# A change to a kernel

A Trainium2 kernel in Tile for eight cores. Each change is traced through the code before it is run; then its result is given, and at the end why.

## The inputs

From the reference program:

~~~python
D_MODEL = 2048
BATCH = 1
SEQ = 256
DEPTH = 1
GRID_W = 64
N_MEM = 256
NA_HEADS = 8
NA_HEAD_DIM = 128
NA_MAX_ROWS = 8
NA_COLS = 16
RET_HEADS = 8
RET_QK_DIM = 128
RET_V_DIM = 256
RET_CHUNK = 128
ROPE_BASE = 10000.0
XA_HEADS = 4
XA_HEAD_DIM = 256
D_FF = 4 * D_MODEL
N_BRANCH = 3
EPS = 1e-6
NA_W = NA_HEADS * NA_HEAD_DIM
RET_QK_W = RET_HEADS * RET_QK_DIM
RET_V_W = RET_HEADS * RET_V_DIM
XA_W = XA_HEADS * XA_HEAD_DIM
IN_SPLITS = (NA_W, NA_W, NA_W, RET_QK_W, RET_QK_W, RET_V_W, RET_V_W, XA_W, D_MODEL, D_MODEL, D_MODEL)
D_IN = sum(IN_SPLITS)
kernel_name = 'hybrid_na_retention_memxattn_encoder'
_drawn_inputs = setup_float32
def setup_float32(seed: int = 0) -> dict:
    key = jax.random.key(0)
    ks = jax.random.split(key, 24)
    f32 = jnp.float32
    def nrm(k, shape, scale):
        return jax.random.normal(k, shape, f32) * scale
    def gain(k, shape):
        return 1.0 + 0.02 * jax.random.normal(k, shape, f32)
    e = 5.0 + np.arange(RET_HEADS, dtype=np.float32)
    base_logit = jnp.asarray(np.log(np.power(2.0, e) - 1.0).astype(np.float32))
    return {
        'x': nrm(ks[0], (BATCH, SEQ, D_MODEL), 1.0),
        'mem': nrm(ks[1], (BATCH, N_MEM, D_MODEL), 1.0),
        'norm_mix_g': gain(ks[2], (DEPTH, D_MODEL)),
        'w_in': nrm(ks[3], (DEPTH, D_MODEL, D_IN), D_MODEL ** -0.5),
        'na_q_norm_g': gain(ks[4], (DEPTH, NA_HEAD_DIM)),
        'na_k_norm_g': gain(ks[5], (DEPTH, NA_HEAD_DIM)),
        'na_rpb': nrm(ks[6], (DEPTH, NA_HEADS, 2 * NA_MAX_ROWS - 1, 2 * NA_COLS - 1), 0.02),
        'ret_decay_logit_fwd': base_logit[None] + nrm(ks[7], (DEPTH, RET_HEADS), 0.01),
        'ret_decay_logit_bwd': base_logit[None] + nrm(ks[8], (DEPTH, RET_HEADS), 0.01),
        'ret_gn_g': gain(ks[9], (DEPTH, RET_V_W)),
        'mem_norm_g': gain(ks[10], (DEPTH, D_MODEL)),
        'w_mem_kv': nrm(ks[11], (DEPTH, D_MODEL, 2 * XA_W), D_MODEL ** -0.5),
        'xa_q_norm_g': gain(ks[12], (DEPTH, XA_HEAD_DIM)),
        'xa_k_norm_g': gain(ks[13], (DEPTH, XA_HEAD_DIM)),
        'w_br_na': nrm(ks[14], (DEPTH, NA_W, D_MODEL), NA_W ** -0.5),
        'w_br_ret': nrm(ks[15], (DEPTH, RET_V_W, D_MODEL), RET_V_W ** -0.5),
        'w_br_mem': nrm(ks[16], (DEPTH, XA_W, D_MODEL), XA_W ** -0.5),
        'w_out': nrm(ks[17], (DEPTH, D_MODEL, D_MODEL), D_MODEL ** -0.5),
        'norm_ffn_g': gain(ks[18], (DEPTH, D_MODEL)),
        'w_ff1': nrm(ks[19], (DEPTH, D_MODEL, D_FF), D_MODEL ** -0.5),
        'w_ff2': nrm(ks[20], (DEPTH, D_FF, D_MODEL), D_FF ** -0.5),
    }
def setup_float32(seed=0):
    import zlib
    import numpy as np
    out = dict(_drawn_inputs(seed))
    spreads = {}
    factors = {'norm_mix_g': 3.82,
     'na_q_norm_g': 113.234,
     'na_k_norm_g': 35.403,
     'na_rpb': 200.0,
     'ret_gn_g': 22.584,
     'mem_norm_g': 21.984,
     'xa_q_norm_g': 21.981,
     'xa_k_norm_g': 8.0,
     'norm_ffn_g': 12.071}
    for name, (base, spread) in spreads.items():
        noise = np.random.default_rng([zlib.crc32(name.encode()), seed]).standard_normal(out[name].shape)
        drawn = base * np.exp(spread * noise) if base else spread * noise
        out[name] = __import__('jax').numpy.asarray(drawn.astype(out[name].dtype))
    for name, factor in factors.items():
        out[name] = (out[name] * factor).astype(out[name].dtype)
    return out
def setup_inputs():
    return {k: jnp.asarray(v).astype(jnp.bfloat16) for k, v in setup_float32(0).items()}
~~~

## The kernel

This version passes the check below.

~~~python
import math
import numpy as np
from concourse import bass, mybir
F32 = mybir.dt.float32
BF16 = mybir.dt.bfloat16
ALU = mybir.AluOpType
ACTF = mybir.ActivationFunctionType
G8 = [list(range(8))]
ALL = ("core_a", "core_b", "hbm")
EPS = 1e-6
DEPTH = 5
def input_shard_spec():
    return {
        "na_rpb": (None, ALL, None, None),
        "ret_decay_logit_fwd": (None, ALL),
        "ret_decay_logit_bwd": (None, ALL),
        "ret_gn_g": (None, ALL),
        "w_br_na": (None, None, ALL),
        "w_br_ret": (None, None, ALL),
        "w_br_mem": (None, None, ALL),
        "w_out": (None, None, ALL),
        "norm_ffn_g": (None, ALL),
        "w_ff1": (None, None, ALL),
        "w_ff2": (None, ALL, None),
    }
def _tables():
    half = 64
    inv = np.power(np.float32(10000.0), -np.arange(half, dtype=np.float32) / half)
    ang = np.arange(256, dtype=np.float32)[None, :] * inv[:, None]
    cos = np.cos(ang).astype(np.float32)
    sin = np.sin(ang).astype(np.float32)
    cs = np.concatenate([cos, cos], 0)
    sn = np.concatenate([sin, -sin], 0)
    c = np.arange(64)
    start = np.clip(c - 8, 0, 48)
    ok = (c[None, :] >= start[:, None]) & (c[None, :] < start[:, None] + 16)
    m = np.where(ok, 0.0, -1e30).astype(np.float32)
    m = np.concatenate([m, m], 0)
    i = np.arange(256)[None, None, :]
    j = np.arange(128)[:, None, None] + 128 * np.arange(2)[None, :, None]
    d = (i - j).astype(np.float32).reshape(128, 512)
    p = np.arange(128)
    flip = np.zeros((128, 128), np.float32)
    flip[p, 64 * (p // 64) + 63 - p % 64] = 1.0
    return np.concatenate([cs, sn, m, np.eye(128, dtype=np.float32), flip], 1), d
def kernel(tc, ins, outs):
    nc = tc.nc
    out = outs[0]
    PE, DVE, ACT, POOL, SP = nc.tensor, nc.vector, nc.scalar, nc.gpsimd, nc.sync
    tabs, dist = _tables()
    tab_d = nc.inline_tensor(tabs)
    dist_d = nc.inline_tensor(dist)
    sid = nc.sync.partition_id()
    gid = nc.gpsimd.partition_id()
    with (
        tc.sbuf_pool(name="one", bufs=1) as P1,
        tc.sbuf_pool(name="wts", bufs=9) as WP,
        tc.sbuf_pool(name="b8", bufs=4) as B8,
        tc.sbuf_pool(name="b4", bufs=5) as B4,
        tc.sbuf_pool(name="tmp", bufs=1) as TP,
        tc.psum_pool(name="mm", bufs=5) as MM,
        tc.psum_pool(name="aux", bufs=3) as AUX,
    ):
        issued = []
        def wdma(o, i):
            inst = SP.dma_start(out=o, in_=i)
            if len(issued) >= DEPTH:
                tc.add_manual_dep(
                    inst.ins,
                    issued[-DEPTH].ins.name,
                    mybir.DependencyInfo(mybir.DependencyClass.Sync, mybir.DependencyReason.DATA),
                    reason="queue depth",
                )
            issued.append(inst)
            return inst
        def mm_ps(shape):
            return MM.tile(shape, F32, name="mmps", tag="mm")
        def aux_ps(shape, dt=F32):
            return AUX.tile(shape, dt, name="auxps", tag="aux")
        xt = B8.tile([128, 2, 2048], BF16, name="xt", tag="b8")
        mt = B8.tile([128, 2, 2048], BF16, name="mt", tag="b8")
        xr = ins["x"][0].rearrange("(a p) f -> p a f", p=128)
        mr = ins["mem"][0].rearrange("(a p) f -> p a f", p=128)
        for a in range(2):
            for h in range(2):
                wdma(xt[:, a, h * 1024:(h + 1) * 1024], xr[:, a, h * 1024:(h + 1) * 1024])
        gvec = P1.tile([43, 128], BF16, name="gvec")
        rows = [("norm_mix_g", 16), ("mem_norm_g", 16), ("norm_ffn_g", 2), ("ret_gn_g", 2), ("na_q_norm_g", 1),
                ("na_k_norm_g", 1), ("xa_q_norm_g", 2), ("xa_k_norm_g", 2)]
        off, gcol = {}, 0
        for n, r in rows:
            ACT.dma_start(out=gvec[gcol:gcol + r, :], in_=ins[n][0].rearrange("(r p) -> r p", p=128))
            off[n] = gcol
            gcol += r
        tab = P1.tile([128, 832], F32, name="tab")
        POOL.dma_start(out=tab[:], in_=tab_d[:, :])
        dst = P1.tile([128, 512], F32, name="dst")
        POOL.dma_start(out=dst[:], in_=dist_d[:, :])
        lg0 = P1.tile([128, 2], BF16, name="lg0")
        for i, n in enumerate(("ret_decay_logit_fwd", "ret_decay_logit_bwd")):
            ACT.dma_start(out=lg0[:, i:i + 1], in_=ins[n][0:1, 0:1].to_broadcast([128, 1]))
        bias = P1.tile([128, 2, 4, 64], BF16, name="bias")
        rpb = ins["na_rpb"]
        for r in range(4):
            src = bass.AP(rpb, (7 - r) * 31 + 15 - 63, [[1, 64], [31, 4], [1, 64]])
            ACT.dma_start(out=bias[(r % 2) * 64:(r % 2) * 64 + 64, r // 2], in_=src)
        xo = P1.tile([128, 2, 256], BF16, name="xo")
        ident = P1.tile([128, 128], BF16, name="ident")
        POOL.tensor_copy(out=ident[:], in_=tab[:, 576:704])
        identf = tab[:, 576:704]
        ones = P1.tile([128, 128], BF16, name="ones")
        POOL.memset(ones[:], 1.0 / 128)
        onesf = P1.tile([128, 128], F32, name="onesf")
        POOL.memset(onesf[:], 1.0)
        one1 = P1.tile([128, 1], BF16, name="one1")
        POOL.memset(one1[:], 1.0)
        epsc = P1.tile([128, 1], F32, name="epsc")
        POOL.memset(epsc[:], EPS)
        def rsqrt(o, i, scale):
            ACT.activation(out=o, in_=i, func=ACTF.Ln, scale=scale, bias=epsc[:])
            ACT.activation(out=o, in_=o, func=ACTF.Exp, scale=-0.5)
        lgt = P1.tile([128, 2], F32, name="lgt")
        lg = P1.tile([128, 2], F32, name="lg")
        DVE.scalar_tensor_tensor(out=lgt[:], in0=lg0[:], scalar=-1.0, in1=lg0[:], op0=ALU.mult, op1=ALU.min)
        ACT.activation(out=lgt[:], in_=lgt[:], func=ACTF.Exp)
        ACT.activation(out=lgt[:], in_=lgt[:], func=ACTF.Ln, bias=1.0)
        DVE.scalar_tensor_tensor(out=lg[:], in0=lg0[:], scalar=0.0, in1=lgt[:], op0=ALU.min, op1=ALU.subtract)
        winr = ins["w_in"][0].rearrange("(k p) c -> p k c", p=128)
        def wtile(parts, dst4=None):
            pass
        def load_cols(t, srcs):
            for q in range(4):
                for o, s in srcs:
                    wdma(o(t)[:, q * 4:(q + 1) * 4], s[:, q * 4:(q + 1) * 4])
        def w256(src):
            t = WP.tile([128, 16, 256], BF16, name="w", tag="w")
            load_cols(t, [(lambda t: t, src)])
            return t
        def w128x2(s0, s1):
            t = WP.tile([128, 2, 16, 128], BF16, name="w", tag="w")
            for j, s in enumerate((s0, s1)):
                for q in range(2):
                    wdma(t[:, j, q * 8:(q + 1) * 8], s[:, q * 8:(q + 1) * 8])
            return t
        def col(base, n, idx=None):
            return winr[:, :, bass.ds((sid if idx is None else idx) * n + base, n)]
        pair = sid // 2
        w_rqk = w128x2(col(3072, 128), col(4096, 128))
        w_rv = w256(col(5120, 256))
        w_naqk = w128x2(col(0, 128), col(1024, 128))
        w_nav = WP.tile([128, 16, 128], BF16, name="w", tag="w")
        for q in range(2):
            wdma(w_nav[:, q * 8:(q + 1) * 8], col(2048, 128)[:, q * 8:(q + 1) * 8])
        for a in range(2):
            wdma(mt[:, a], mr[:, a])
        w_xq = w256(col(9216, 256, pair))
        wmr = ins["w_mem_kv"][0].rearrange("(k p) c -> p k c", p=128)
        w_mk = w256(wmr[:, :, bass.ds(pair * 256, 256)])
        w_mv = w256(wmr[:, :, bass.ds(pair * 256 + 1024, 256)])
        w_rg = w256(col(7168, 256))
        wdma(xo[:], ins["x"][0].rearrange("(a p) f -> p a f", p=128)[:, :, bass.ds(sid * 256, 256)])
        w_g = [w256(col(10240 + 2048 * b, 256)) for b in (0, 2, 1)]
        w_bnm = WP.tile([128, 16, 256], BF16, name="w", tag="w")
        for j, n in enumerate(("w_br_na", "w_br_mem")):
            r = ins[n][0].rearrange("(k p) c -> p k c", p=128)
            for q in range(2):
                wdma(w_bnm[:, j * 8 + q * 4:j * 8 + q * 4 + 4], r[:, q * 4:q * 4 + 4])
        w_bret = w256(ins["w_br_ret"][0].rearrange("(k p) c -> p k c", p=128))
        w_o = w256(ins["w_out"][0].rearrange("(k p) c -> p k c", p=128))
        f1r = ins["w_ff1"][0].rearrange("(k p) c -> p k c", p=128)
        w_f1 = [w256(f1r[:, :, j * 256:(j + 1) * 256]) for j in range(4)]
        f2r = ins["w_ff2"][0].rearrange("(k p) c -> p k c", p=128)
        w_f2 = []
        for j in range(4):
            t = WP.tile([128, 2, 2048], BF16, name="w", tag="w")
            for q in range(4):
                wdma(t[:, q // 2, (q % 2) * 1024:(q % 2 + 1) * 1024],
                     f2r[:, 2 * j + q // 2, (q % 2) * 1024:(q % 2 + 1) * 1024])
            w_f2.append(t)
        gps = aux_ps([128, 43], BF16)
        PE.transpose(gps[:, 0:gcol], gvec[0:gcol, :], ident[0:gcol, 0:gcol])
        g = P1.tile([128, 43], F32, name="g")
        DVE.tensor_copy(out=g[:, 0:gcol], in_=gps[:, 0:gcol])
        gq = P1.tile([128, 4], F32, name="gq")
        o = off["na_q_norm_g"]
        DVE.tensor_scalar(out=gq[:, 0:1], in0=g[:, o:o + 1], scalar1=128 ** -0.5, scalar2=None, op0=ALU.mult)
        o = off["xa_q_norm_g"]
        DVE.tensor_scalar(out=gq[:, 1:3], in0=g[:, o:o + 2], scalar1=256 ** -0.5, scalar2=None, op0=ALU.mult)
        def prep(src, gname, name):
            hT = B8.tile([128, 16, 256], BF16, name=name + "T", tag="b8")
            ss = P1.tile([128, 2], F32, name=name + "ss")
            rc = P1.tile([128, 2], F32, name=name + "rc")
            rb = P1.tile([128, 256], F32, name=name + "rb")
            junk = B4.tile([128, 2048], BF16, name="junk", tag="b4")
            for a in range(2):
                ACT.activation(out=junk[:], in_=src[:, a], func=ACTF.Square, accum_out=ss[:, a:a + 1])
            go = off[gname]
            for k4 in range(4):
                ps = MM.tile([128, 4, 256], BF16, name="tps", tag="mm")
                for kk in range(4):
                    for a in range(2):
                        k = k4 * 4 + kk
                        PE.transpose(ps[:, kk, a * 128:(a + 1) * 128], src[:, a, k * 128:(k + 1) * 128], ident[:])
                DVE.tensor_tensor(
                    out=hT[:, k4 * 4:(k4 + 1) * 4], in0=ps[:],
                    in1=g[:, go + k4 * 4:go + (k4 + 1) * 4].unsqueeze(2).to_broadcast([128, 4, 256]), op=ALU.mult)
            rsqrt(rc[:], ss[:], 1.0 / 2048)
            dg = TP.tile([128, 2, 128], F32, name="dg")
            rps = aux_ps([128, 256])
            for a in range(2):
                DVE.tensor_scalar(out=dg[:, a], in0=identf, scalar1=rc[:, a:a + 1], scalar2=None, op0=ALU.mult)
                PE.matmul(rps[:, a * 128:(a + 1) * 128], lhsT=onesf[:], rhs=dg[:, a], start=True, stop=True)
            ACT.copy(out=rb[:], in_=rps[:])
            return hT, rc, rb
        hT, rc, rb = prep(xt, "norm_mix_g", "h")
        cosr = P1.tile([128, 256], F32, name="cosr")
        sinr = P1.tile([128, 256], F32, name="sinr")
        POOL.tensor_tensor(out=cosr[:], in0=tab[:, 0:256], in1=rb[:], op=ALU.mult)
        POOL.tensor_tensor(out=sinr[:], in0=tab[:, 256:512], in1=rb[:], op=ALU.mult)
        hq = B4.tile([128, 16, 128], BF16, name="hq", tag="b4")
        rbq = P1.tile([128, 128], F32, name="rbq")
        qoff = (gid % 2) * 128
        POOL.tensor_copy(out=hq[:], in_=hT[:, :, bass.ds(qoff, 128)])
        POOL.tensor_copy(out=rbq[:], in_=rb[:, bass.ds(qoff, 128)])
        dtab = P1.tile([128, 512], F32, name="dtab")
        da = TP.tile([128, 512], F32, name="da")
        POOL.tensor_scalar(out=da[:], in0=dst[:], scalar1=0.0, scalar2=lg[:, 0:1], op0=ALU.max, op1=ALU.mult)
        db = TP.tile([128, 512], F32, name="db")
        POOL.tensor_scalar(out=db[:], in0=dst[:], scalar1=0.0, scalar2=lg[:, 1:2], op0=ALU.min, op1=ALU.mult)
        POOL.tensor_tensor(out=da[:], in0=da[:], in1=db[:], op=ALU.subtract)
        ACT.activation(out=dtab[:], in_=da[:], func=ACTF.Exp)
        bm = P1.tile([128, 2, 4, 64], F32, name="bm")
        flip = P1.tile([128, 128], BF16, name="flip")
        POOL.tensor_copy(out=flip[:], in_=tab[:, 704:832])
        bps = aux_ps([128, 2, 4, 64])
        PE.matmul(bps[:], lhsT=flip[:], rhs=bias[:], start=True, stop=True)
        for b in range(2):
            DVE.tensor_tensor(out=bm[:, b], in0=bps[:, b],
                              in1=tab[:, 512:576].unsqueeze(1).to_broadcast([128, 4, 64]), op=ALU.add)
        def colT(ps, w, rhs):
            for k in range(16):
                PE.matmul(ps, lhsT=w(k), rhs=rhs(k), start=(k == 0), stop=(k == 15))
        def rope(j):
            ps = mm_ps([128, 256])
            colT(ps[:], lambda k: w_rqk[:, j, k], lambda k: hT[:, k])
            a = TP.tile([128, 256], F32, name="ropa")
            b = TP.tile([128, 256], F32, name="ropb")
            r = P1.tile([128, 256], BF16, name=f"rope{j}")
            DVE.tensor_tensor(out=a[:], in0=ps[:], in1=cosr[:], op=ALU.mult)
            DVE.tensor_tensor(out=b[0:64], in0=ps[64:128], in1=sinr[64:128], op=ALU.mult)
            DVE.tensor_tensor(out=b[64:128], in0=ps[0:64], in1=sinr[0:64], op=ALU.mult)
            POOL.tensor_tensor(out=r[:], in0=a[:], in1=b[:], op=ALU.add)
            return r
        def rows_proj(w, src, r, n, name):
            t = P1.tile([128, 2, n], BF16, name=name)
            for a in range(2):
                ps = mm_ps([128, n])
                for k in range(16):
                    PE.matmul(ps[:], lhsT=src[:, k, a * 128:(a + 1) * 128], rhs=w[:, k], start=(k == 0), stop=(k == 15))
                ACT.activation(out=t[:, a], in_=ps[:], func=ACTF.Copy, scale=r[:, a:a + 1])
            return t
        rq = rope(0)
        rk = rope(1)
        rv = rows_proj(w_rv, hT, rc, 256, "rv")
        def normed(zs, n, parts, gcols, name, dt):
            sq = TP.tile([128, 512], BF16, name="sq")
            sqv = sq[:, 0:parts * n].rearrange("p (a n) -> p a n", a=parts)
            ACT.activation(out=sqv, in_=zs, func=ACTF.Square)
            ps = aux_ps([128, n])
            for i in range(parts):
                PE.matmul(ps[:], lhsT=ones[:], rhs=sqv[:, i], start=(i == 0), stop=(i == parts - 1))
            r = TP.tile([128, 256], F32, name="nr")
            rsqrt(r[:, 0:n], ps[:], 1.0 / parts)
            t = P1.tile([128, parts, n], dt, name=name)
            for i in range(parts):
                DVE.scalar_tensor_tensor(out=t[:, i], in0=zs[:, i], scalar=gcols(i), in1=r[:, 0:n], op0=ALU.mult,
                                         op1=ALU.mult)
            return t
        def na_vec(j, gc, name):
            ps = mm_ps([128, 256])
            colT(ps[:], lambda k: w_naqk[:, j, k], lambda k: hT[:, k])
            z = TP.tile([128, 1, 256], F32, name="naz")
            DVE.tensor_tensor(out=z[:, 0], in0=ps[:], in1=rb[:], op=ALU.mult)
            return normed(z[:], 256, 1, gc, name, BF16)
        naq = na_vec(0, lambda i: gq[:, 0:1], "naq")
        nko = off["na_k_norm_g"]
        nak = na_vec(1, lambda i: g[:, nko:nko + 1], "nak")
        nav = rows_proj(w_nav, hT, rc, 128, "nav")
        sps = aux_ps([128, 2, 256])
        for j in range(2):
            PE.matmul(sps[:, j], lhsT=rk[:, j * 128:(j + 1) * 128], rhs=rq[:], start=True, stop=True)
        sT = P1.tile([128, 2, 256], BF16, name="sT")
        DVE.scalar_tensor_tensor(out=sT[:], in0=sps[:], scalar=128 ** -0.5,
                                 in1=dtab[:].rearrange("p (a n) -> p a n", a=2), op0=ALU.mult, op1=ALU.mult)
        ops = aux_ps([128, 2, 256])
        for e in range(2):
            for j in range(2):
                PE.matmul(ops[:, e], lhsT=rv[:, j, e * 128:(e + 1) * 128], rhs=sT[:, j], start=(j == 0), stop=(j == 1))
        of = P1.tile([128, 2, 256], F32, name="of")
        ob = P1.tile([128, 2, 256], BF16, name="ob")
        ACT.copy(out=ob[:], in_=ops[:])
        DVE.tensor_copy(out=of[:], in_=ops[:])
        mps = aux_ps([128, 256])
        for e in range(2):
            PE.matmul(mps[:], lhsT=ones[:], rhs=ob[:, e], start=(e == 0), stop=(e == 1))
        ot = P1.tile([128, 2, 256], F32, name="ot")
        for e in range(2):
            DVE.scalar_tensor_tensor(out=ot[:, e], in0=mps[:], scalar=-0.5, in1=of[:, e], op0=ALU.mult, op1=ALU.add)
        osq = P1.tile([128, 2, 256], BF16, name="osq")
        ACT.activation(out=osq[:], in_=ot[:], func=ACTF.Square)
        vps = aux_ps([128, 256])
        for e in range(2):
            PE.matmul(vps[:], lhsT=ones[:], rhs=osq[:, e], start=(e == 0), stop=(e == 1))
        gr = P1.tile([128, 256], F32, name="gr")
        rsqrt(gr[:], vps[:], 0.5)
        POOL.tensor_tensor(out=ot[:], in0=ot[:], in1=gr[:].unsqueeze(1).to_broadcast([128, 2, 256]), op=ALU.mult)
        def softmaxT(s, nb, name):
            nm = TP.tile([128, 2], F32, name="nm")
            DVE.tensor_reduce(out=nm[:, 0:nb], in_=s, axis=mybir.AxisListType.X, op=ALU.max, negate=True)
            p = TP.tile([128, 2, 256], BF16, name="p")
            sm = TP.tile([128, 2], F32, name="sm")
            for b in range(nb):
                ACT.activation(out=p[:, b], in_=s[:, b], func=ACTF.Exp, bias=nm[:, b:b + 1], accum_out=sm[:, b:b + 1])
            DVE.reciprocal(out=sm[:, 0:nb], in_=sm[:, 0:nb])
            for b in range(nb):
                DVE.tensor_scalar(out=p[:, b], in0=p[:, b], scalar1=sm[:, b:b + 1], scalar2=None, op0=ALU.mult)
            tp = aux_ps([128, 2, nb * 128], BF16)
            for b in range(nb):
                for kb in range(2):
                    PE.transpose(tp[:, kb, b * 128:(b + 1) * 128], p[:, b, kb * 128:(kb + 1) * 128], ident[:])
            pT = P1.tile([128, 2, nb * 128], BF16, name=name)
            ACT.copy(out=pT[:], in_=tp[:])
            return pT
        nps = aux_ps([128, 2, 256])
        for b in range(2):
            PE.matmul(nps[:, b], lhsT=naq[:, 0, b * 128:(b + 1) * 128], rhs=nak[:, 0], start=True, stop=True)
        ns = P1.tile([128, 2, 256], F32, name="ns")
        DVE.tensor_tensor(out=ns[:], in0=nps[:], in1=bm[:].rearrange("p a r c -> p a (r c)"), op=ALU.add)
        npT = softmaxT(ns[:], 2, "npT")
        nops = aux_ps([128, 256])
        for kb in range(2):
            PE.matmul(nops[:], lhsT=nav[:, kb], rhs=npT[:, kb], start=(kb == 0), stop=(kb == 1))
        o_na = P1.tile([128, 256], BF16, name="o_na")
        ACT.copy(out=o_na[:], in_=nops[:])
        def gather(dst_t, src_t, pat):
            with tc.collective(replica_groups=G8, shared_outs=[dst_t], sems=1) as cc:
                (recv,) = cc.sems
                inc = cc.remote_dma_broadcast_einops(dst_t, src_t, remote_sem=recv, repeat=pat)
                cc.wait_inc(recv, inc, acquire=[dst_t])
        a_na = B4.tile([128, 8, 256], BF16, name="a_na", tag="b4")
        gather(a_na[:], o_na[:], "R p f -> S p R f")
        mT, mc, mb = prep(mt, "mem_norm_g", "m")
        zx = P1.tile([128, 2, 128], F32, name="zx")
        xps = mm_ps([128, 2, 128])
        for b in range(2):
            colT(xps[:, b], lambda k: w_xq[:, k, b * 128:(b + 1) * 128], lambda k: hq[:, k])
        DVE.tensor_tensor(out=zx[:], in0=xps[:], in1=rbq[:].unsqueeze(1).to_broadcast([128, 2, 128]), op=ALU.mult)
        qx = normed(zx[:], 128, 2, lambda i: gq[:, 1 + i:2 + i], "qx", F32)
        zk = P1.tile([128, 2, 256], F32, name="zk")
        for b in range(2):
            kps = mm_ps([128, 256])
            colT(kps[:], lambda k: w_mk[:, k, b * 128:(b + 1) * 128], lambda k: mT[:, k])
            DVE.tensor_tensor(out=zk[:, b], in0=kps[:], in1=mb[:], op=ALU.mult)
        xko = off["xa_k_norm_g"]
        kx = normed(zk[:], 256, 2, lambda i: g[:, xko + i:xko + i + 1], "kx", F32)
        mv = rows_proj(w_mv, mT, mc, 256, "mv")
        xsp = aux_ps([128, 1, 256])
        for b in range(2):
            PE.matmul(xsp[:, 0], lhsT=qx[:, b], rhs=kx[:, b], start=(b == 0), stop=(b == 1))
        xpT = softmaxT(xsp[:], 1, "xpT")
        xop = aux_ps([128, 2, 128])
        for b in range(2):
            for kb in range(2):
                PE.matmul(xop[:, b], lhsT=mv[:, kb, b * 128:(b + 1) * 128], rhs=xpT[:, kb], start=(kb == 0),
                          stop=(kb == 1))
        o_mem = P1.tile([128, 2, 128], BF16, name="o_mem")
        ACT.copy(out=o_mem[:], in_=xop[:])
        a_mem = B4.tile([128, 8, 2, 128], BF16, name="a_mem", tag="b4")
        gather(a_mem[:], o_mem[:], "R p a f -> S p R a f")
        rgp = mm_ps([128, 2, 256])
        for e in range(2):
            colT(rgp[:, e], lambda k: w_rg[:, k, e * 128:(e + 1) * 128], lambda k: hT[:, k])
        zg = P1.tile([128, 2, 256], F32, name="zg")
        tg0 = P1.tile([128, 2, 256], F32, name="tg0")
        rb2 = rb[:].unsqueeze(1).to_broadcast([128, 2, 256])
        DVE.tensor_tensor(out=zg[:], in0=rgp[:], in1=rb2, op=ALU.mult)
        ACT.activation(out=tg0[:], in_=zg[:], func=ACTF.Exp, scale=-1.0)
        POOL.tensor_scalar(out=tg0[:], in0=tg0[:], scalar1=1.0, scalar2=None, op0=ALU.add)
        DVE.reciprocal(out=tg0[:], in_=tg0[:])
        POOL.tensor_tensor(out=zg[:], in0=tg0[:], in1=zg[:], op=ALU.mult)
        o_ret = P1.tile([128, 2, 256], BF16, name="o_ret")
        go = off["ret_gn_g"]
        for e in range(2):
            DVE.scalar_tensor_tensor(out=o_ret[:, e], in0=ot[:, e], scalar=g[:, go + e:go + e + 1], in1=zg[:, e], op0=ALU.mult,
                                     op1=ALU.mult)
        a_ret = B8.tile([128, 8, 2, 256], BF16, name="a_ret", tag="b8")
        gather(a_ret[:], o_ret[:], "R p a f -> S p R a f")
        tg = []
        for b in range(3):
            gp = mm_ps([128, 2, 256])
            for e in range(2):
                colT(gp[:, e], lambda k: w_g[b][:, k, e * 128:(e + 1) * 128], lambda k: hT[:, k])
            z = TP.tile([128, 2, 256], F32, name="gz")
            t = P1.tile([128, 2, 256], F32, name=f"tg{b + 1}")
            DVE.tensor_tensor(out=z[:], in0=gp[:], in1=rb2, op=ALU.mult)
            ACT.activation(out=t[:], in_=z[:], func=ACTF.Exp, scale=-1.0)
            POOL.tensor_scalar(out=t[:], in0=t[:], scalar1=1.0, scalar2=None, op0=ALU.add)
            DVE.reciprocal(out=t[:], in_=t[:])
            tg.append(t)
        xoT = P1.tile([128, 2, 256], F32, name="xoT")
        xops = aux_ps([128, 2, 256], BF16)
        for a in range(2):
            for e in range(2):
                PE.transpose(xops[:, e, a * 128:(a + 1) * 128], xo[:, a, e * 128:(e + 1) * 128], ident[:])
        ACT.copy(out=xoT[:], in_=xops[:])
        a_mg = []
        for h in range(2):
            hs = slice(h * 128, (h + 1) * 128)
            pn, pm, pr = mm_ps([128, 2, 128]), mm_ps([128, 2, 128]), mm_ps([128, 2, 128])
            for e in range(2):
                es = slice(e * 128, (e + 1) * 128)
                for k in range(8):
                    PE.matmul(pn[:, e], lhsT=w_bnm[:, k, es], rhs=a_na[:, k, hs], start=(k == 0), stop=(k == 7))
            for e in range(2):
                es = slice(e * 128, (e + 1) * 128)
                for k in range(8):
                    PE.matmul(pm[:, e], lhsT=w_bnm[:, 8 + k, es], rhs=a_mem[:, (k // 2) * 2 + h, k % 2],
                              start=(k == 0), stop=(k == 7))
            for e in range(2):
                es = slice(e * 128, (e + 1) * 128)
                for k in range(16):
                    PE.matmul(pr[:, e], lhsT=w_bret[:, k, es], rhs=a_ret[:, k // 2, k % 2, hs], start=(k == 0),
                              stop=(k == 15))
            m0 = TP.tile([128, 2, 128], F32, name="m0")
            m1 = TP.tile([128, 2, 128], F32, name="m1")
            m2 = TP.tile([128, 2, 128], F32, name="m2")
            mg = TP.tile([128, 2, 128], BF16, name="mg")
            for m, t, p in ((m0, tg[0], pn), (m1, tg[1], pm), (m2, tg[2], pr)):
                DVE.tensor_tensor(out=m[:], in0=t[:, :, hs], in1=p[:], op=ALU.mult)
                if m is m1:
                    DVE.tensor_tensor(out=m0[:], in0=m0[:], in1=m1[:], op=ALU.add)
            DVE.tensor_tensor(out=mg[:], in0=m0[:], in1=m2[:], op=ALU.add)
            am = B4.tile([128, 8, 2, 128], BF16, name=f"a_mg{h}", tag="b4")
            gather(am[:], mg[:], "R p a f -> S p R a f")
            a_mg.append(am)
        x1T = P1.tile([128, 2, 256], F32, name="x1T")
        fo = off["norm_ffn_g"]
        ssl = P1.tile([128, 2], F32, name="ssl")
        x1k = P1.tile([128, 2, 256], F32, name="x1k")
        a_x1 = []
        for h in range(2):
            hs = slice(h * 128, (h + 1) * 128)
            po = mm_ps([128, 2, 128])
            for e in range(2):
                for k in range(16):
                    PE.matmul(po[:, e], lhsT=w_o[:, k, e * 128:(e + 1) * 128], rhs=a_mg[h][:, k // 2, k % 2],
                              start=(k == 0), stop=(k == 15))
            xg = TP.tile([128, 2, 128], BF16, name="xg")
            DVE.tensor_tensor(out=x1T[:, :, hs], in0=po[:], in1=xoT[:, :, hs], op=ALU.add)
            for e in range(2):
                DVE.tensor_scalar(out=xg[:, e], in0=x1T[:, e, hs], scalar1=g[:, fo + e:fo + e + 1], scalar2=None,
                                  op0=ALU.mult)
            ax = B4.tile([128, 8, 2, 128], BF16, name=f"a_x1{h}", tag="b4")
            gather(ax[:], xg[:], "R p a f -> S p R a f")
            a_x1.append(ax)
            xs = TP.tile([128, 2, 128], BF16, name="xs")
            ACT.activation(out=xs[:], in_=x1T[:, :, hs], func=ACTF.Square)
            sp = aux_ps([128, 1])
            for e in range(2):
                PE.matmul(sp[:], lhsT=xs[:, e], rhs=one1[:], start=(e == 0), stop=(e == 1))
            DVE.tensor_copy(out=ssl[:, h:h + 1], in_=sp[:])
            xk = aux_ps([128, 256])
            for e in range(2):
                PE.transpose(xk[:, e * 128:(e + 1) * 128], x1T[:, e, hs], identf)
            ACT.copy(out=x1k[:, h], in_=xk[:])
        ssa = P1.tile([128, 8, 2], F32, name="ssa")
        gather(ssa[:], ssl[:], "R p f -> S p R f")
        r2 = P1.tile([128, 2], F32, name="r2")
        DVE.tensor_reduce(out=r2[:], in_=ssa[:].rearrange("p r h -> p h r"), axis=mybir.AxisListType.X, op=ALU.add)
        DVE.tensor_scalar(out=r2[:], in0=r2[:], scalar1=1.0 / 2048, scalar2=EPS, op0=ALU.mult, op1=ALU.add)
        DVE.reciprocal(out=r2[:], in_=r2[:])
        act = P1.tile([128, 2, 8, 128], BF16, name="act")
        for h in range(2):
            for b4 in range(2):
                fp = mm_ps([128, 4, 128])
                for bb in range(4):
                    b = b4 * 4 + bb
                    for k in range(16):
                        PE.matmul(fp[:, bb], lhsT=w_f1[b // 2][:, k, (b % 2) * 128:(b % 2 + 1) * 128],
                                  rhs=a_x1[h][:, k // 2, k % 2], start=(k == 0), stop=(k == 15))
                rl = TP.tile([128, 4, 128], F32, name="rl")
                ACT.activation(out=rl[:], in_=fp[:], func=ACTF.Relu)
                DVE.tensor_tensor(out=act[:, h, b4 * 4:(b4 + 1) * 4], in0=rl[:], in1=fp[:], op=ALU.mult)
        for h in range(2):
            part = B4.tile([128, 2048], BF16, name=f"part{h}", tag="b4")
            for c in range(4):
                yp = mm_ps([128, 512])
                for k in range(8):
                    PE.matmul(yp[:], lhsT=act[:, h, k], rhs=w_f2[k // 2][:, k % 2, c * 512:(c + 1) * 512],
                              start=(k == 0), stop=(k == 7))
                eng = ACT.copy if c % 2 else DVE.tensor_copy
                eng(out=part[:, c * 512:(c + 1) * 512], in_=yp[:])
            rs = B4.tile([128, 8, 256], BF16, name=f"rs{h}", tag="b4")
            with tc.collective(replica_groups=G8, shared_outs=[rs[:]], sems=1) as cc:
                (recv,) = cc.sems
                inc = cc.remote_dma_broadcast_einops(rs[:], part[:].rearrange("p (s f) -> p s f", s=8),
                                                     remote_sem=recv, rearrange="R p S f -> S p R f")
                cc.wait_inc(recv, inc, acquire=[rs[:]])
            yp = mm_ps([128, 256])
            for r in range(8):
                PE.matmul(yp[:], lhsT=ident[:], rhs=rs[:, r], start=(r == 0), stop=(r == 7))
            fin = P1.tile([128, 256], BF16, name=f"fin{h}")
            DVE.scalar_tensor_tensor(out=fin[:], in0=yp[:], scalar=r2[:, h:h + 1], in1=x1k[:, h], op0=ALU.mult,
                                     op1=ALU.add)
            fa = B4.tile([128, 8, 256], BF16, name=f"fa{h}", tag="b4")
            gather(fa[:], fin[:], "R p f -> S p R f")
            SP.dma_start(out=out[0, h * 128:(h + 1) * 128, :], in_=fa[:].rearrange("p r f -> p (r f)"))
~~~

## The check

Each version is built for the chip and then run in the instruction-level simulator with its race detector on. The run must end, and the outputs must be finite and agree with the reference within bounds. A version can fail by a data race, a semaphore race, a deadlock, NaN or inf, wrong values, a read of memory that it has not written, or a refusal by the build. The simulator fills memory that was never written with NaN and refuses most reads of bytes that still belong to an earlier tile. Tile gives a tile its slot at its first write; tiles of one tag take their slots in the order in which the code first writes them, while other ready work may be reordered; a deadlock over slots is found when the kernel is built. The race detector takes semaphore waits and drains, with what follows from them, as order. Queue order serves between TensorE's matmuls and transposes, except in the row-tile case below; on another engine it does not order a compute instruction's write after an earlier compute instruction's read, whatever the distance. It also counts as data races, when nothing orders them, two engines on one PSUM bank and 32-partition quadrant, reads included; two matmuls from different row tiles of one tiling mode into one bank and quadrant; and two Pool instructions in which different Q7 cores both read or both write the same 16 partitions, the cores being counted from each operand's start partition. A wait on an engine's compute instruction covers its earlier compute instructions. Most reads of SBUF or PSUM bytes last written under another tensor's name are refused, padding included.

## Change 1, to the kernel above

~~~diff
--- before.py
+++ after.py
@@ -1,4 +1,5 @@
 import math
+import ml_dtypes
 import numpy as np
 from concourse import bass, mybir
 F32 = mybir.dt.float32
@@ -36,25 +37,23 @@
     ok = (c[None, :] >= start[:, None]) & (c[None, :] < start[:, None] + 16)
     m = np.where(ok, 0.0, -1e30).astype(np.float32)
     m = np.concatenate([m, m], 0)
-    i = np.arange(256)[None, None, :]
-    j = np.arange(128)[:, None, None] + 128 * np.arange(2)[None, :, None]
-    d = (i - j).astype(np.float32).reshape(128, 512)
     p = np.arange(128)
     flip = np.zeros((128, 128), np.float32)
     flip[p, 64 * (p // 64) + 63 - p % 64] = 1.0
-    return np.concatenate([cs, sn, m, np.eye(128, dtype=np.float32), flip], 1), d
+    sq = np.concatenate([np.eye(128, dtype=np.float32), flip], 1).astype(ml_dtypes.bfloat16)
+    return np.concatenate([cs, sn, m], 1), sq
 def kernel(tc, ins, outs):
     nc = tc.nc
     out = outs[0]
     PE, DVE, ACT, POOL, SP = nc.tensor, nc.vector, nc.scalar, nc.gpsimd, nc.sync
-    tabs, dist = _tables()
+    tabs, perm = _tables()
     tab_d = nc.inline_tensor(tabs)
-    dist_d = nc.inline_tensor(dist)
+    perm_d = nc.inline_tensor(perm)
     sid = nc.sync.partition_id()
     gid = nc.gpsimd.partition_id()
     with (
         tc.sbuf_pool(name="one", bufs=1) as P1,
-        tc.sbuf_pool(name="wts", bufs=9) as WP,
+        tc.sbuf_pool(name="wts", bufs=12) as WP,
         tc.sbuf_pool(name="b8", bufs=4) as B8,
         tc.sbuf_pool(name="b4", bufs=5) as B4,
         tc.sbuf_pool(name="tmp", bufs=1) as TP,
@@ -84,6 +83,12 @@
         for a in range(2):
             for h in range(2):
                 wdma(xt[:, a, h * 1024:(h + 1) * 1024], xr[:, a, h * 1024:(h + 1) * 1024])
+        ACT.preload_act_table_set("natural_log_exp_and_others")
+        perm = P1.tile([128, 256], BF16, name="perm")
+        ACT.dma_start(out=perm[:], in_=perm_d[:, :])
+        ident, flip = perm[:, 0:128], perm[:, 128:256]
+        tab = P1.tile([128, 576], F32, name="tab")
+        ACT.dma_start(out=tab[:], in_=tab_d[:, :])
         gvec = P1.tile([43, 128], BF16, name="gvec")
         rows = [("norm_mix_g", 16), ("mem_norm_g", 16), ("norm_ffn_g", 2), ("ret_gn_g", 2), ("na_q_norm_g", 1),
                 ("na_k_norm_g", 1), ("xa_q_norm_g", 2), ("xa_k_norm_g", 2)]
@@ -92,10 +97,8 @@
             ACT.dma_start(out=gvec[gcol:gcol + r, :], in_=ins[n][0].rearrange("(r p) -> r p", p=128))
             off[n] = gcol
             gcol += r
-        tab = P1.tile([128, 832], F32, name="tab")
-        POOL.dma_start(out=tab[:], in_=tab_d[:, :])
-        dst = P1.tile([128, 512], F32, name="dst")
-        POOL.dma_start(out=dst[:], in_=dist_d[:, :])
+        dst = TP.tile([128, 2, 256], F32, name="f2a")
+        POOL.iota(dst[:], [[-128, 2], [1, 256]], base=0, channel_multiplier=-1, allow_small_or_imprecise_dtypes=True)
         lg0 = P1.tile([128, 2], BF16, name="lg0")
         for i, n in enumerate(("ret_decay_logit_fwd", "ret_decay_logit_bwd")):
             ACT.dma_start(out=lg0[:, i:i + 1], in_=ins[n][0:1, 0:1].to_broadcast([128, 1]))
@@ -105,9 +108,8 @@
             src = bass.AP(rpb, (7 - r) * 31 + 15 - 63, [[1, 64], [31, 4], [1, 64]])
             ACT.dma_start(out=bias[(r % 2) * 64:(r % 2) * 64 + 64, r // 2], in_=src)
         xo = P1.tile([128, 2, 256], BF16, name="xo")
-        ident = P1.tile([128, 128], BF16, name="ident")
-        POOL.tensor_copy(out=ident[:], in_=tab[:, 576:704])
-        identf = tab[:, 576:704]
+        identf = P1.tile([128, 128], F32, name="identf")
+        POOL.tensor_copy(out=identf[:], in_=ident)
         ones = P1.tile([128, 128], BF16, name="ones")
         POOL.memset(ones[:], 1.0 / 128)
         onesf = P1.tile([128, 128], F32, name="onesf")
@@ -208,7 +210,7 @@
             dg = TP.tile([128, 2, 128], F32, name="dg")
             rps = aux_ps([128, 256])
             for a in range(2):
-                DVE.tensor_scalar(out=dg[:, a], in0=identf, scalar1=rc[:, a:a + 1], scalar2=None, op0=ALU.mult)
+                DVE.tensor_scalar(out=dg[:, a], in0=identf[:], scalar1=rc[:, a:a + 1], scalar2=None, op0=ALU.mult)
                 PE.matmul(rps[:, a * 128:(a + 1) * 128], lhsT=onesf[:], rhs=dg[:, a], start=True, stop=True)
             ACT.copy(out=rb[:], in_=rps[:])
             return hT, rc, rb
@@ -223,15 +225,14 @@
         POOL.tensor_copy(out=hq[:], in_=hT[:, :, bass.ds(qoff, 128)])
         POOL.tensor_copy(out=rbq[:], in_=rb[:, bass.ds(qoff, 128)])
         dtab = P1.tile([128, 512], F32, name="dtab")
-        da = TP.tile([128, 512], F32, name="da")
-        POOL.tensor_scalar(out=da[:], in0=dst[:], scalar1=0.0, scalar2=lg[:, 0:1], op0=ALU.max, op1=ALU.mult)
-        db = TP.tile([128, 512], F32, name="db")
-        POOL.tensor_scalar(out=db[:], in0=dst[:], scalar1=0.0, scalar2=lg[:, 1:2], op0=ALU.min, op1=ALU.mult)
+        dst = dst[:].rearrange("p a n -> p (a n)")
+        da = TP.tile([128, 512], F32, name="f2b")
+        POOL.tensor_scalar(out=da[:], in0=dst, scalar1=0.0, scalar2=lg[:, 0:1], op0=ALU.max, op1=ALU.mult)
+        db = TP.tile([128, 512], F32, name="f2c")
+        POOL.tensor_scalar(out=db[:], in0=dst, scalar1=0.0, scalar2=lg[:, 1:2], op0=ALU.min, op1=ALU.mult)
         POOL.tensor_tensor(out=da[:], in0=da[:], in1=db[:], op=ALU.subtract)
         ACT.activation(out=dtab[:], in_=da[:], func=ACTF.Exp)
         bm = P1.tile([128, 2, 4, 64], F32, name="bm")
-        flip = P1.tile([128, 128], BF16, name="flip")
-        POOL.tensor_copy(out=flip[:], in_=tab[:, 704:832])
         bps = aux_ps([128, 2, 4, 64])
         PE.matmul(bps[:], lhsT=flip[:], rhs=bias[:], start=True, stop=True)
         for b in range(2):
@@ -296,14 +297,14 @@
         for e in range(2):
             for j in range(2):
                 PE.matmul(ops[:, e], lhsT=rv[:, j, e * 128:(e + 1) * 128], rhs=sT[:, j], start=(j == 0), stop=(j == 1))
-        of = P1.tile([128, 2, 256], F32, name="of")
+        of = TP.tile([128, 2, 256], F32, name="f2a")
         ob = P1.tile([128, 2, 256], BF16, name="ob")
         ACT.copy(out=ob[:], in_=ops[:])
         DVE.tensor_copy(out=of[:], in_=ops[:])
         mps = aux_ps([128, 256])
         for e in range(2):
             PE.matmul(mps[:], lhsT=ones[:], rhs=ob[:, e], start=(e == 0), stop=(e == 1))
-        ot = P1.tile([128, 2, 256], F32, name="ot")
+        ot = TP.tile([128, 2, 256], F32, name="f2b")
         for e in range(2):
             DVE.scalar_tensor_tensor(out=ot[:, e], in0=mps[:], scalar=-0.5, in1=of[:, e], op0=ALU.mult, op1=ALU.add)
         osq = P1.tile([128, 2, 256], BF16, name="osq")
@@ -334,7 +335,7 @@
         nps = aux_ps([128, 2, 256])
         for b in range(2):
             PE.matmul(nps[:, b], lhsT=naq[:, 0, b * 128:(b + 1) * 128], rhs=nak[:, 0], start=True, stop=True)
-        ns = P1.tile([128, 2, 256], F32, name="ns")
+        ns = TP.tile([128, 2, 256], F32, name="f2c")
         DVE.tensor_tensor(out=ns[:], in0=nps[:], in1=bm[:].rearrange("p a r c -> p a (r c)"), op=ALU.add)
         npT = softmaxT(ns[:], 2, "npT")
         nops = aux_ps([128, 256])
@@ -356,7 +357,7 @@
             colT(xps[:, b], lambda k: w_xq[:, k, b * 128:(b + 1) * 128], lambda k: hq[:, k])
         DVE.tensor_tensor(out=zx[:], in0=xps[:], in1=rbq[:].unsqueeze(1).to_broadcast([128, 2, 128]), op=ALU.mult)
         qx = normed(zx[:], 128, 2, lambda i: gq[:, 1 + i:2 + i], "qx", F32)
-        zk = P1.tile([128, 2, 256], F32, name="zk")
+        zk = TP.tile([128, 2, 256], F32, name="f2a")
         for b in range(2):
             kps = mm_ps([128, 256])
             colT(kps[:], lambda k: w_mk[:, k, b * 128:(b + 1) * 128], lambda k: mT[:, k])
@@ -380,8 +381,8 @@
         rgp = mm_ps([128, 2, 256])
         for e in range(2):
             colT(rgp[:, e], lambda k: w_rg[:, k, e * 128:(e + 1) * 128], lambda k: hT[:, k])
-        zg = P1.tile([128, 2, 256], F32, name="zg")
-        tg0 = P1.tile([128, 2, 256], F32, name="tg0")
+        zg = TP.tile([128, 2, 256], F32, name="f2c")
+        tg0 = TP.tile([128, 2, 256], F32, name="f2d")
         rb2 = rb[:].unsqueeze(1).to_broadcast([128, 2, 256])
         DVE.tensor_tensor(out=zg[:], in0=rgp[:], in1=rb2, op=ALU.mult)
         ACT.activation(out=tg0[:], in_=zg[:], func=ACTF.Exp, scale=-1.0)
@@ -400,7 +401,7 @@
             gp = mm_ps([128, 2, 256])
             for e in range(2):
                 colT(gp[:, e], lambda k: w_g[b][:, k, e * 128:(e + 1) * 128], lambda k: hT[:, k])
-            z = TP.tile([128, 2, 256], F32, name="gz")
+            z = TP.tile([128, 2, 256], F32, name="f2a")
             t = P1.tile([128, 2, 256], F32, name=f"tg{b + 1}")
             DVE.tensor_tensor(out=z[:], in0=gp[:], in1=rb2, op=ALU.mult)
             ACT.activation(out=t[:], in_=z[:], func=ACTF.Exp, scale=-1.0)
@@ -471,7 +472,7 @@
             DVE.tensor_copy(out=ssl[:, h:h + 1], in_=sp[:])
             xk = aux_ps([128, 256])
             for e in range(2):
-                PE.transpose(xk[:, e * 128:(e + 1) * 128], x1T[:, e, hs], identf)
+                PE.transpose(xk[:, e * 128:(e + 1) * 128], x1T[:, e, hs], identf[:])
             ACT.copy(out=x1k[:, h], in_=xk[:])
         ssa = P1.tile([128, 8, 2], F32, name="ssa")
         gather(ssa[:], ssl[:], "R p f -> S p R f")
@@ -488,7 +489,7 @@
                     for k in range(16):
                         PE.matmul(fp[:, bb], lhsT=w_f1[b // 2][:, k, (b % 2) * 128:(b % 2 + 1) * 128],
                                   rhs=a_x1[h][:, k // 2, k % 2], start=(k == 0), stop=(k == 15))
-                rl = TP.tile([128, 4, 128], F32, name="rl")
+                rl = TP.tile([128, 4, 128], F32, name="f2d")
                 ACT.activation(out=rl[:], in_=fp[:], func=ACTF.Relu)
                 DVE.tensor_tensor(out=act[:, h, b4 * 4:(b4 + 1) * 4], in0=rl[:], in1=fp[:], op=ALU.mult)
         for h in range(2):
~~~

### Trace

1. Hunks in order.
 - `ml_dtypes` is imported. `_tables` drops the distance table and returns `[cs, sn, m]`, 128+... columns to be counted below, plus a bf16 eye/flip array.
 - `perm_d` replaces `dist_d`.
 - `wts` goes from `bufs=9` to `bufs=12`.
 - An ACT table preload is added. `perm` [128,256] bf16 and `tab` [128,576] F32 are loaded from ACT.
 - `dst` becomes an iota tile in TP, name `f2a`.
 - `ident`/`flip` become views, and `identf` becomes its own F32 tile.
 - Names `f2a`..`f2d` now carry `dst, of, zk, z` / `da, ot` / `db, ns, zg` / `tg0, rl`. No PSUM tag or semaphore is altered by hand.

2. Table columns. `cs` is 256 columns, `sn` 256 and `m` 64, so 576, equal to `tab`'s width. Reads stay at `0:256`, `256:512` and `512:576`. `perm` is 128+128 = 256 columns; the 0/1 values are exact in bf16. The shapes agree.

3. Does the iota give the old distance? Old: d = i - (p + 128a), flattened (a, i). New: pattern `[[-128, 2], [1, 256]]`, base 0, `channel_multiplier=-1`, so value = -128a + i - p. At p=0, a=0, i=0 it is 0; at p=5, a=1, i=7 it is -126; at p=127, a=1, i=255 it is 0. The old table gives the same three. The range is -255..255, exact in F32. The Trainium skill names GPSIMD for iota, and SBUF is a legal destination. `dst[:].rearrange("p a n -> p (a n)")` is contiguous, 512 wide.

4. Views as operands. `ident[:]`, `ident[0:gcol, 0:gcol]` and `flip[:]` now index a view. The printed code already indexes views (`zs[:, i]` with `z[:]` passed), so this is ordinary. `identf[:]` is written by `POOL.tensor_copy(out=identf[:], in_=ident)` before the `dg` and `xk` reads, under its own name. Both `perm` and `tab` are filled whole by one DMA each before any reader, and Tile derives the waits.

5. ACT preload. The named set holds exp and ln, the only transcendentals used besides filler functions (Square, Copy, Relu). The builder method's definition is not printed.

6. Shared TP names with one slot: does any tile outlive the next first write?
 - `f2a`: `dst` is last read by `db`'s `tensor_scalar`; `of` is first written later and last read by the two `ot` writes; `zk` is next, last read in `normed(zk[:] ...)`; then `z` three times, each last read by its Exp. Each closes before the next opens.
 - `f2b`: `da` is last read by the `dtab` Exp; then `ot`, live until `o_ret`. No third tile follows.
 - `f2c`: `db` ends at the subtract; `ns` ends in `softmaxT`'s Exp; `zg` follows.
 - `f2d`: `tg0` ends at the `zg` multiply; `rl` follows.
 Every last use precedes the next first write in code order, so no slot cycle arises. All these tiles are 2048 bytes and fully written before being read, so neither padding nor stale names matter.

7. Weight slots. 22 tiles are allocated: 4 early (`w_rqk, w_rv, w_naqk, w_nav`), 4 (`w_xq, w_mk, w_mv, w_rg`), 3 `w_g`, `w_bnm`, `w_bret`, `w_o`, 4 + 4 FFN. With 12 slots `w_bret`, the thirteenth, reuses `w_rqk`'s. More slots only loosen the waits; the `issued[-DEPTH]` dependency always points backward.

8. Does it fit? Slot cost is 16·256·2 = 8192 bytes, so three more add 24576. The removals need counting. Bytes per partition, small tiles rounded to 32:
 - P1 setup: gvec 256, perm 512, tab 2304, lg0 32, bias 1024, xo 1024, identf 512, ones 256, onesf 512, one1/epsc/lgt/lg 128, g 192, gq 32 = 6784.
 - Two prep sets of ss, rc, rb: 2176. Running 8960.
 - cosr, sinr 2048; rbq 512; dtab 2048; bm 2048; rope0/1 1024; rv 1024; naq, nak 1024; nav 512 → 19200.
 - sT, ob, osq, gr 4096; npT 1024; o_na 512 → 24832.
 - zx 1024; qx 1024; kx 2048; mv 1024; xpT 512; o_mem 512; o_ret 1024 → 32000.
 - tg1..3 6144; xoT, x1T, x1k 6144; ssl, ssa, r2 128; act 4096; fin0/1 1024 → 49536.
 - TP: dg 1024; f2a..d 8192; ropa, ropb 2048; sq, nr, naz 3072; nm, sm 64; p 1024; m0..m2 3072; mg, xg, xs 1536 → 20032.
 - WP 12·8192 = 98304; B8 4·8192 = 32768; B4 5·4096 = 20480.
 Total: 49536 + 20032 + 98304 + 32768 + 20480 = 221120.

9. Against the limit. The Trainium skill's SBUF page gives 224 KiB active less 16 KiB of DMA-descriptor scratch, about 208 KiB = 212992 bytes. 221120 is 8128 over.

10. Cross-check with the passing version. P1 there adds dst 2048, tab +1024, and of, ot, ns, zk, zg, tg0 12288; ident 256 + flip 256 stand against perm 512, and identf 512 is absent. That is +14848, or 64384. TP is equal, since da, db, gz and rl were also four 2048-byte names. WP was 73728. The sum is 211392, under 212992 by 1600. The count is therefore consistent with the passing kernel: the change frees 14848 and spends 24576, net +9728 against 1600 of room.

11. Could the scratch be free now that POOL issues no `dma_start`? The carveout is described as a fixed reserve, and no printed line sets or shrinks it. All pools are opened in one `with`, so none can overlay another.

12. Weighing. Values, liveness, names and order all close. The space sum does not: one weight slot too many against the reserve, certain on every schedule and met at build, before any run. What remains open is whether the reserve applies in full. The forecast is a refusal by the build for lack of SBUF.

Verdict before the run: the build refuses it (chance of passing: 15 in 100).

### Result

The version was refused by the build.

~~~text
ValueError: Not enough space for pool "tmp" with 19.5625 kb per partition, max_allocated=0 in MemoryType.SB. There was 11.46875 kb per partition left
Pool allocated at kernel.py:59
~~~

## Trying a fix

Steps 8 to 10 found it. The message's `tmp` needs 19.5625 kb (20032 bytes, step 8's figure) against 11.46875 kb (11744): 8288 short. Returning one 8192-byte `wts` slot leaves 96 missing; letting same-shaped `dg` and `m0` share a slot supplies 1024 more.

~~~diff
--- before.py
+++ after.py
@@ -54,5 +54,5 @@
     with (
         tc.sbuf_pool(name="one", bufs=1) as P1,
-        tc.sbuf_pool(name="wts", bufs=12) as WP,
+        tc.sbuf_pool(name="wts", bufs=11) as WP,
         tc.sbuf_pool(name="b8", bufs=4) as B8,
         tc.sbuf_pool(name="b4", bufs=5) as B4,
@@ -208,5 +208,5 @@
                     in1=g[:, go + k4 * 4:go + (k4 + 1) * 4].unsqueeze(2).to_broadcast([128, 4, 256]), op=ALU.mult)
             rsqrt(rc[:], ss[:], 1.0 / 2048)
-            dg = TP.tile([128, 2, 128], F32, name="dg")
+            dg = TP.tile([128, 2, 128], F32, name="m0")
             rps = aux_ps([128, 256])
             for a in range(2):
~~~

The room before `tmp` grows to 11744 + 8192 = 19936 bytes and `tmp` shrinks to 19008, leaving 928. Both `dg` tiles have their last reads in the `prep` matmuls, before the first `m0` write, so the shared slot makes no cycle. Eleven weight slots are more than the nine that passed. The refusal may still hide a fault in the table preload or the iota; values and order otherwise look sound. Chance of passing: 84 in 100.

The patched version passed the check.

The patched version passes, which confirms that 11 weight slots with the shared `m0` slot fit; it was not run on a chip. No run tested either hunk alone. The patch cures the shortage. It gives up one of the three added slots, and the second `prep` call's `dg` stays ahead of the first `m0` write, as the code already has it. Returning a second `wts` slot would, by the same count, fit without sharing.

## Why change 1 failed

All pools are opened in one `with`, so their sizes add up, and `tmp`, the fifth SBUF pool, gets what the four before it left.

The first four take 49536 + 98304 + 32768 + 20480 = 201088 bytes by the printed shapes. With the room that the message gives, the implied limit is 212832, which is 160 below the 212992 of the Trainium skill's SBUF page; no printed line accounts for the difference.

The kernel before the change sums to 211392. It was protected by its nine weight slots, with 1440 bytes to spare. The patched version sums to 211904, 928 under the implied limit.

On a chip. The build refuses this version, so no program exists and nothing reaches a chip.

The trace in hindsight. The forecast was right, and by the real cause. Steps 8 to 10 decided it, and step 8's figure for `tmp` is exact.

Step 9, "221120 is 8128 over", is false: the message gives 8288, since the implied limit is 212832 and not 212992. For the same reason step 10's "against 1600 of room" is wrong: the room was 1440 bytes. Step 12's "one weight slot too many" falls with them: 8288 is more than one slot's 8192 bytes, so by this count one returned slot needed at least 96 bytes more from elsewhere.

Step 5 rested on the unprinted preload method. The patched version was built with that call and passed.

The result settles step 11's doubt: the space was not free. The pass of the patched version, with eleven slots, agrees with steps 2 to 6 for the remaining hunks; step 7's reuse with twelve slots never ran.

To carry over. When a change adds slots or tile bytes to any pool, whatever it frees elsewhere, total in bytes every pool that is open at the same time, and treat 208 KiB as approximate: here the builder's limit came out 160 bytes lower by the printed shapes.
